# Rescheduling the last head group's attention stages against output unit 0, and splitting the final scaled store into three unequal column pieces

A Trainium2 kernel in raw Bass, reviewed for correctness before it was run.

## The reference

~~~python
import math
import jax
import jax.numpy as jnp
from jax import lax
import numpy as np
D_MODEL = 4096
BATCH = 1
SEQ = 256
DEPTH = 1
HEAD_DIM = 128
N_SB_HEADS = 16
N_DIL_HEADS = 16
SB_WIDTH = N_SB_HEADS * HEAD_DIM
DIL_WIDTH = N_DIL_HEADS * HEAD_DIM
MIX_WIDTH = SB_WIDTH + DIL_WIDTH
SPLIT_SIZES = (SB_WIDTH, SB_WIDTH, SB_WIDTH, SB_WIDTH, DIL_WIDTH, DIL_WIDTH, DIL_WIDTH, DIL_WIDTH)
IN_COLS = sum(SPLIT_SIZES)
SPLIT_POINTS = tuple(sum(SPLIT_SIZES[:i + 1]) for i in range(len(SPLIT_SIZES) - 1))
Q_BLOCK = 128
DIL_PAIRS = ((128, 1), (512, 4), (2048, 16))
ALIBI_MAX_BIAS = 8.0
EPS = 1e-6
kernel_name = 'hybrid_stickbreak_dilated_block'
def rmsnorm(x, g):
    xf = x.astype(jnp.float32)
    y = xf * lax.rsqrt(jnp.mean(xf * xf, axis=-1, keepdims=True) + EPS)
    return (y * g.astype(jnp.float32)).astype(x.dtype)
def split_heads(t, n_heads):
    b, s, _ = t.shape
    return t.reshape(b, s, n_heads, HEAD_DIM).transpose(0, 2, 1, 3)
def head_rmsnorm_merge(y, g):
    b, h, s, d = y.shape
    yf = y.astype(jnp.float32)
    yf = yf * lax.rsqrt(jnp.mean(yf * yf, axis=-1, keepdims=True) + EPS)
    return yf.transpose(0, 2, 1, 3).reshape(b, s, h * d) * g.astype(jnp.float32)
def alibi_slopes(n_heads):
    return jnp.exp2(-ALIBI_MAX_BIAS * jnp.arange(1, n_heads + 1, dtype=jnp.float32) / n_heads)
def stick_breaking_attention(q, k, v):
    b, h, s, d = q.shape
    nb = s // Q_BLOCK
    inv_sqrt_d = 1.0 / math.sqrt(d)
    kf = k.astype(jnp.float32)
    vf = v.astype(jnp.float32)
    qb = q.astype(jnp.float32).reshape(b, h, nb, Q_BLOCK, d).transpose(2, 0, 1, 3, 4)
    k_pos = jnp.arange(s)
    def one_block(args):
        qi, blk = args
        z = jnp.einsum('bhqd,bhkd->bhqk', qi, kf) * inv_sqrt_d
        q_pos = blk * Q_BLOCK + jnp.arange(Q_BLOCK)
        mask = k_pos[None, :] < q_pos[:, None]
        log_beta = jax.nn.log_sigmoid(z)
        log_one_minus = jnp.where(mask, jax.nn.log_sigmoid(-z), 0.0)
        suffix = lax.cumsum(log_one_minus, axis=3, reverse=True) - log_one_minus
        a = jnp.where(mask, jnp.exp(log_beta + suffix), 0.0)
        return jnp.einsum('bhqk,bhkd->bhqd', a, vf)
    out = lax.map(one_block, (qb, jnp.arange(nb)))
    return out.transpose(1, 2, 0, 3, 4).reshape(b, h, s, d)
def dilated_branch(q, k, v, slopes, window, dilation):
    b, h, s, d = q.shape
    n = window // dilation
    L = s // dilation
    Lp = -(-L // n) * n
    nb = Lp // n
    inv_sqrt_d = 1.0 / math.sqrt(d)
    def to_local(t):
        t = t.astype(jnp.float32).reshape(b, h, L, dilation, d).transpose(0, 1, 3, 2, 4)
        t = jnp.pad(t, ((0, 0), (0, 0), (0, 0), (0, Lp - L), (0, 0)))
        return t.reshape(b, h, dilation, nb, n, d)
    def with_prev(t):
        prev = jnp.pad(t, ((0, 0), (0, 0), (0, 0), (1, 0), (0, 0), (0, 0)))[:, :, :, :-1]
        return jnp.concatenate([prev, t], axis=4)
    ql = to_local(q)
    kw = with_prev(to_local(k))
    vw = with_prev(to_local(v))
    qi = jnp.arange(n)[:, None]
    ki = jnp.arange(2 * n)[None, :] - n
    steps = qi - ki
    blk = jnp.arange(nb)[:, None, None]
    valid = (steps >= 0)[None] & (steps <= n)[None] & ((blk * n + ki[None]) >= 0)
    dist = (steps * dilation).astype(jnp.float32)
    sc = jnp.einsum('bhrnqd,bhrnkd->bhrnqk', ql, kw) * inv_sqrt_d
    sc = sc - slopes[None, :, None, None, None, None] * dist
    sc = jnp.where(valid, sc, -jnp.inf)
    m = jnp.max(sc, axis=-1, keepdims=True)
    p = jnp.exp(sc - m)
    den = jnp.sum(p, axis=-1, keepdims=True)
    num = jnp.einsum('bhrnqk,bhrnkd->bhrnqd', p, vw)
    def from_local(t):
        x_dim = t.shape[-1]
        t = t.reshape(b, h, dilation, Lp, x_dim)[:, :, :, :L]
        return t.transpose(0, 1, 3, 2, 4).reshape(b, h, s, x_dim)
    return from_local(num), from_local(den), from_local(m)
def dilated_attention(q, k, v):
    slopes = alibi_slopes(q.shape[1])
    parts = [dilated_branch(q, k, v, slopes, w, r) for (w, r) in DIL_PAIRS]
    m_all = parts[0][2]
    for part in parts[1:]:
        m_all = jnp.maximum(m_all, part[2])
    num = sum(pn * jnp.exp(pm - m_all) for (pn, _, pm) in parts)
    den = sum(pd * jnp.exp(pm - m_all) for (_, pd, pm) in parts)
    return num / den
def setup_inputs(seed: int = 0) -> dict:
    key = jax.random.key(seed)
    ks = jax.random.split(key, 10)
    x = jax.random.normal(ks[0], (BATCH, SEQ, D_MODEL), jnp.float32)
    c = jax.random.normal(ks[1], (BATCH, D_MODEL), jnp.float32)
    w_ada = jax.random.normal(ks[2], (DEPTH, D_MODEL, 3 * D_MODEL), jnp.float32) * D_MODEL ** -0.5
    b_ada = 0.01 * jax.random.normal(ks[3], (DEPTH, 3 * D_MODEL), jnp.float32)
    g_norm = 1.0 + 0.1 * jax.random.normal(ks[4], (DEPTH, D_MODEL), jnp.float32)
    w_in = jax.random.normal(ks[5], (DEPTH, D_MODEL, IN_COLS), jnp.float32) * D_MODEL ** -0.5
    g_sb = 1.0 + 0.1 * jax.random.normal(ks[6], (DEPTH, SB_WIDTH), jnp.float32)
    g_dil = 1.0 + 0.1 * jax.random.normal(ks[7], (DEPTH, DIL_WIDTH), jnp.float32)
    w_out = jax.random.normal(ks[8], (DEPTH, MIX_WIDTH, D_MODEL), jnp.float32) * MIX_WIDTH ** -0.5
    g_final = 1.0 + 0.1 * jax.random.normal(ks[9], (D_MODEL,), jnp.float32)
    return {'x': x, 'c': c, 'w_ada': w_ada, 'b_ada': b_ada, 'g_norm': g_norm,
            'w_in': w_in, 'g_sb': g_sb, 'g_dil': g_dil, 'w_out': w_out, 'g_final': g_final}
def reference(x, c, w_ada, b_ada, g_norm, w_in, g_sb, g_dil, w_out, g_final):
    cs = jax.nn.silu(c.astype(jnp.float32))
    for layer in range(DEPTH):
        mod = cs @ w_ada[layer].astype(jnp.float32) + b_ada[layer].astype(jnp.float32)
        shift, scale, gate = jnp.split(mod, 3, axis=-1)
        h = rmsnorm(x, g_norm[layer]).astype(jnp.float32) * (1.0 + scale[:, None, :]) + shift[:, None, :]
        proj = jnp.einsum('bsd,de->bse', h.astype(x.dtype), w_in[layer])
        sb_q, sb_k, sb_v, sb_z, dl_q, dl_k, dl_v, dl_z = jnp.split(proj, SPLIT_POINTS, axis=-1)
        y_sb = stick_breaking_attention(split_heads(sb_q, N_SB_HEADS), split_heads(sb_k, N_SB_HEADS),
                                        split_heads(sb_v, N_SB_HEADS))
        y_sb = head_rmsnorm_merge(y_sb, g_sb[layer]) * jax.nn.silu(sb_z.astype(jnp.float32))
        y_dl = dilated_attention(split_heads(dl_q, N_DIL_HEADS), split_heads(dl_k, N_DIL_HEADS),
                                 split_heads(dl_v, N_DIL_HEADS))
        y_dl = head_rmsnorm_merge(y_dl, g_dil[layer]) * jax.nn.silu(dl_z.astype(jnp.float32))
        y = jnp.concatenate([y_sb, y_dl], axis=-1).astype(x.dtype)
        out = jnp.einsum('bse,ed->bsd', y, w_out[layer])
        x = x + (gate[:, None, :] * out.astype(jnp.float32)).astype(x.dtype)
    return rmsnorm(x, g_final)
_drawn_inputs = setup_inputs
def setup_inputs(seed=0):
    import zlib
    import numpy as np
    out = dict(_drawn_inputs(seed))
    spreads = {}
    factors = {'b_ada': 4.867}
    for name, (base, spread) in spreads.items():
        noise = np.random.default_rng([zlib.crc32(name.encode()), seed]).standard_normal(out[name].shape)
        drawn = base * np.exp(spread * noise) if base else spread * noise
        out[name] = jnp.asarray(drawn.astype(out[name].dtype))
    for name, factor in factors.items():
        out[name] = (out[name] * factor).astype(out[name].dtype)
    return out
~~~

## The kernel before

This version passed the check below.

Parts that the change does not touch are left out, as marked.

~~~python
from contextlib import ExitStack
import numpy as np
import concourse.bass as bass
from concourse import mybir
F32 = mybir.dt.float32
F32R = mybir.dt.float32r
BF16 = mybir.dt.bfloat16
I32 = mybir.dt.int32
ALU = mybir.AluOpType
ACT = mybir.ActivationFunctionType
AX = mybir.AxisListType
P = 128
S = 256
SB = S // P
D = 4096
KC = D // P
HEADS = 32
SB_HEADS = 16
HG = 4
GW = HG * P
GROUPS = HEADS // HG
SB_GROUPS = SB_HEADS // HG
PARTS = 4
UNITS = 3
TK = 4
TPU = KC // TK
TILE = TK * GW
RING = 4
PHASES = D // GW
ADA_TILES = 2 * TPU
ORDER = [("q", 0)] + [("z", G) for G in range(GROUPS)] + [("k", 0), ("v", 0)]
Z0, NZ = 1, GROUPS
PHASE = "a" * (ADA_TILES - len(ORDER) + 1) + "w" + "aw" * (len(ORDER) - 1)
LAST = "wwwwgwwgwwgwwgw"
assert PHASE.count("a") == ADA_TILES and PHASE.count("w") == LAST.count("w") == len(ORDER)
assert len(PHASE) % RING == len(LAST) % RING == RING - 1
FIRST_ENTRIES = ADA_TILES
PHASE_USES = len(PHASE)
LAST_BASE = FIRST_ENTRIES + (PHASES - 1) * (PHASE_USES + 1)
LAST_USES = FIRST_ENTRIES + (PHASES - 1) * PHASE_USES
SKIPPED = PHASES
WIDE = [[2, 5, 8, 11], [2, 5, 8, 11], [2, 5, 8, 11]]
NARROW = [[3, 8], [4], [4]]
WIDE_GROUPS = SB_GROUPS + 1
OUT_UNITS = D // GW
WIDE_GATES = sum(len(u) for u in WIDE)
NARROW_GATES = sum(len(u) for u in NARROW)
WIDE_ENTRIES = UNITS * TPU + WIDE_GATES
NARROW_ENTRIES = UNITS * TPU + NARROW_GATES
PROJ_BASE = LAST_BASE + len(LAST) + 1
NARROW_BASE = PROJ_BASE + (WIDE_GROUPS - 1) * WIDE_ENTRIES
OUT_BASE = NARROW_BASE + (GROUPS - WIDE_GROUPS) * NARROW_ENTRIES
assert all(n % RING == 0 for n in (FIRST_ENTRIES, LAST_BASE, WIDE_ENTRIES, NARROW_ENTRIES, PROJ_BASE))
GATE_LAST = LAST.count("g") // 2
GATE_WIDE = WIDE_GATES // 2
GATE_NARROW = NARROW_GATES // 2
GATE_BASE_NARROW = GATE_LAST + (WIDE_GROUPS - 1) * GATE_WIDE
assert GATE_BASE_NARROW + (GROUPS - WIDE_GROUPS) * GATE_NARROW == KC
KEYS = 3 * P
VW = P + 1
EPS = 1e-6
INV_SQRT_D = float(P) ** -0.5
SLOPES = [2.0 ** (-8.0 * (h + 1) / (HEADS - SB_HEADS)) for h in range(HEADS - SB_HEADS)]
MASKED = -1.0e30
WINDOW = 128
ACC_PER_GROUP = 2 * HG + SB
ACC_AT = [0, HG, 2 * HG]
ACC_FIRST = 2 * 3
OUT_ACC = ACC_FIRST + (GROUPS - 1) * ACC_PER_GROUP
TILES_FIRST = 3 * (TPU - 1)
W_FIRST = TPU * len(ORDER)
OUT_TILES = TILES_FIRST + (GROUPS - 1) * UNITS * (TPU - 1)
MASK_STEPS = 14
def build(nc, x, c, w_ada, b_ada, g_norm, w_in, g_sb, g_dil, w_out, g_final, out):
    x_rows = x.rearrange("o (s p) d -> p (o s) d", p=P)
    out_rows = out.rearrange("o (s p) d -> p (o s) d", p=P)
    ada_rows = w_ada.rearrange("l (k p) e -> (l k) p e", p=P)
    ada_tiles = w_ada.rearrange("l (t k p) e -> (l t) p k e", p=P, k=TK)
    in_tiles = w_in.rearrange("l (t k p) e -> (l t) p k e", p=P, k=TK)
    out_tiles = w_out.rearrange("l (t k p) e -> (l t) p k e", p=P, k=TK)
    with ExitStack() as ctx:
        def sb(name, shape, dt=F32):
            return ctx.enter_context(nc.sbuf_tensor(name, shape, dt))
        def sem(name):
            return ctx.enter_context(nc.semaphore(name))
        act_split = sb("act_split", [P, KC, 2 * S], F32R)
        act_t = sb("act_t", [P, KC, S])
        xnew = act_t[:, :, :].rearrange("p k s -> p (k s)").rearrange("p (s d) -> p s d", s=SB)
        ring = sb("ring", [P, RING, TILE])
        w_hi = sb("w_hi", [P, 2, TK, GW], F32R)
        w_lo = sb("w_lo", [P, 2, TK, GW], F32R)
        ada_acc = sb("ada_acc", [P, D])
        mod_acc = ada_acc[:, :].rearrange("p (j kk a e) -> p j kk a e", j=2, kk=2, a=2)
        heads_in = sb("heads_in", [P, 4, HG * S])
# ... lines 95 to 142 left out
        acc = ctx.enter_context(nc.psum_tensor("acc", [P, 4, 512], F32))
        att = ctx.enter_context(nc.psum_tensor("att", [P, 4, 512], F32))
# ... lines 145 to 239 left out
        def _(sp):
            def tile(slot, src):
                sp.dma_start(ring[:, slot, :].rearrange("p (k e) -> p k e", k=TK), src).then_inc(raw_ready[slot], 16)
            def gate(slot, k, half):
                lo = 2 * D + half * (D // 2)
                sp.dma_start(ring[:, slot, :], ada_rows[k, :, lo:lo + D // 2]).then_inc(raw_ready[slot], 16)
            def in_col(g_part, g_rest, t):
                return g_part * (PARTS * SB_HEADS * P) + g_rest * GW + t * SB_HEADS * P
            for n in range(ADA_TILES):
                if n >= RING:
                    sp.wait_ge(ring_used, n - RING + 1)
                tile(n % RING, ada_tiles[n // 2, :, :, n % 2 * D:n % 2 * D + GW])
            def order_col(r):
                name, G = ORDER[r]
                return in_col(G // SB_GROUPS, G % SB_GROUPS, "qkvz".index(name))
            with sp.Fori(1, PHASES) as j:
                for e, kind in enumerate(PHASE):
                    sp.wait_ge(ring_used, j * PHASE_USES + FIRST_ENTRIES - PHASE_USES + freed(e))
                    if kind == "a":
                        n = positions("a", PHASE).index(e)
# ... lines 260 to 263 left out
            for e, kind in enumerate(LAST):
                sp.wait_ge(ring_used, LAST_USES + freed(e))
                if kind == "w":
                    col = order_col(positions("w", LAST).index(e))
# ... lines 268 to 271 left out
            def group(g, wide, part, rest):
                ng = 0
                for t in range(UNITS):
                    i = 0
                    for e in range(TPU + len(gates_at(wide, t))):
                        n = unit_entry(wide, t) + e
                        sp.wait_ge(ring_used, group_uses(g, wide) + freed(n))
                        if e in gates_at(wide, t):
                            first = (GATE_WIDE, GATE_LAST - GATE_WIDE) if wide else (
                                GATE_NARROW, GATE_BASE_NARROW - WIDE_GROUPS * GATE_NARROW)
                            gate(n % RING, g * first[0] + first[1] + ng // 2, ng % 2)
                            ng += 1
                        else:
                            tile(n % RING, in_tiles[i, :, :, bass.ds(in_col(part, rest, t), GW)])
                            i += 1
            with sp.Fori(1, SB_GROUPS) as g:
                group(g, True, 0, g)
            group(SB_GROUPS, True, 1, 0)
            with sp.Fori(WIDE_GROUPS, GROUPS) as g:
                group(g, False, 1, g - SB_GROUPS)
            def out_piece(v):
                sp.dma_start(g_final_row[:, :], g_final[bass.ds(v * GW, GW)].rearrange("(o e) -> o e", o=1)
                             .to_broadcast([P, GW])).then_inc(xg_ready, 16)
                sp.wait_ge(split_lo, 2 * TPU)
                sp.dma_start(xnew[:, :, bass.ds(v * GW, GW)], x_rows[:, :, bass.ds(v * GW, GW)]).then_inc(xg_ready, 16)
            def out_unit(v, first=False):
                for e in range(TPU):
                    sp.wait_ge(ring_used, v * TPU + OUT_BASE - SKIPPED + e - RING + 1)
                    sp.dma_start(ring[:, e % RING, :].rearrange("p (k e) -> p k e", k=TK),
                                 out_tiles[e, :, :, bass.ds(v * GW, GW)]).then_inc(raw_ready[e % RING], 16)
                    if e == 0 and not first:
                        if not isinstance(v, int) or v > 1:
                            sp.wait_ge(gained, v * SB - SB)
                        out_piece(v - 1)
            out_unit(0, first=True)
            out_unit(1)
            with sp.Fori(1, OUT_UNITS // 2) as i:
                out_unit(i * 2)
                out_unit(i * 2 + 1)
            sp.wait_ge(gained, (OUT_UNITS - 1) * SB)
            out_piece(OUT_UNITS - 1)
            for n in range(2):
                sp.wait_ge(scaled_v, n + 1)
                sp.dma_start(out_rows[:, 0, n * D // 2:(n + 1) * D // 2], xnew[:, 0, n * D // 2:(n + 1) * D // 2]).then_inc(out_done, 16)
                sp.wait_ge(scaled_s, n + 1)
                sp.dma_start(out_rows[:, 1, n * D // 2:(n + 1) * D // 2], xnew[:, 1, n * D // 2:(n + 1) * D // 2]).then_inc(out_done, 16)
            sp.wait_ge(out_done, 64)
        @block.gpsimd
        def _(pool):
            pool.memset(ident[:, :], 0.0).then_inc(ident_ready, 1)
            pool.wait_ge(ident_ready, 1)
            pool.affine_select(out=ident[:, :], in_=ident[:, :], compare_op=ALU.not_equal, fill=1.0, base=0,
                               pattern=[[-1, P]], channel_multiplier=1).then_inc(ident_ready, 1)
            for a, dq in ((0, 0), (1, P), (2, 0)):
                pool.iota(pos_t[:, a * P:(a + 1) * P], pattern=[[1, P]], base=dq, channel_multiplier=-1)
                pool.iota(pos_n[:, a * P:(a + 1) * P], pattern=[[-1, P]], base=dq, channel_multiplier=1).then_inc(pos_ready, 1)
            pool.memset(ones[:, :], 1.0)
            for h, s in enumerate(SLOPES):
                pool.memset(slope[:, h:h + 1], s)
            pool.memset(minus_half[:, :, :], -0.5).then_inc(ident_ready, 1)
            pool.wait_ge(ident_ready, 3)
            for s in range(SB):
                pool.wait_ge(x_squared, s + 1)
                pool.tensor_scalar(x_sum[:, s:s + 1], x_sum[:, s:s + 1], 1.0 / D, EPS, ALU.mult, ALU.add).then_inc(x_stat, 1)
                pool.wait_ge(x_stat, 3 * s + 1)
                pool.tensor_tensor(x_sum[:, s:s + 1], x_sum[:, s:s + 1], minus_half[:, 0, 0:1], ALU.pow).then_inc(x_stat, 1)
                pool.wait_ge(x_stat, 3 * s + 2)
                if s:
                    pool.wait_ge(x_turned, TPU)
                pool.tensor_scalar(diag[:, :], ident[:, :], x_sum[:, s:s + 1], None, ALU.mult).then_inc(x_stat, 1)
            def act_lo(i, n):
                pool.wait_ge(split_hi, n + 1)
# ... lines 344 to 349 left out
            def z_adds(j, u):
                for s in range(SB):
                    n = (u - NZ) * SB + s + 1
                    pool.wait_ge(z_part_taken, j * (NZ * SB) + n)
                    if isinstance(j, int) and j == 1:
                        pool.wait_ge(zeroed, 1)
                    else:
# ... lines 357 to 361 left out
            def z_silu(u):
                pool.wait_ge(sigma_ready, u + 1)
                pool.tensor_tensor(z_set(u), z_set(u), z_sums[u], ALU.mult).then_inc(z_ready, 1)
            act_lo(0, 0)
            for u in range(NZ):
# ... lines 367 to 391 left out
            pool.wait_ge(tail_step, 2)
            pool.tensor_tensor(out_rstd[:, :], out_sum[:, :], minus_half[:, 0, :], ALU.pow).then_inc(out_rstd_ready, 1)
        @block.scalar
        def _(act):
# ... lines 396 to 405 left out
            for s in range(SB):
# ... lines 407 to 414 left out
                if s == 0:
                    act.dma_start(x_half, x_rows[:, 1, :]).then_inc(x_ready, 16)
            def hi(slot, m, m1):
                act.activation(w_hi[:, m1, :, :].rearrange("p k e -> p (k e)"), ring[:, slot, :], ACT.Copy).then_inc(hi_ready, 1)
            def split(g, wide, t, i, ahead=False):
                done = g * (UNITS * (TPU - 1)) + TILES_FIRST - UNITS * (TPU - 1) + (UNITS if ahead else t) * (TPU - 1)
                if i >= 2:
# ... lines 422 to 445 left out
            def h_hi(j):
                act.wait_ge(h_ready, j + 1)
                act.activation(act_split[:, bass.ds(j * TK, TK), 0:S], act_t[:, bass.ds(j * TK, TK), :], ACT.Copy).then_inc(split_hi, 1)
            def y_hi(i):
                if i == 0:
                    act.wait_ge(acc_done, OUT_ACC)
                act.wait_ge(y_taken, HG * (i + 1))
                act.activation(act_split[:, i * TK:(i + 1) * TK, 0:S], act_t[:, i * TK:(i + 1) * TK, :], ACT.Copy).then_inc(split_hi, 1)
            def probs_job(G, stick, j):
                act.wait_ge(scores_ready, G * HG + j + 1) if stick else None
                if stick:
                    if j >= 2:
# ... lines 458 to 500 left out
            def phase(j, par):
                h_hi(j - 1)
                for r in range(len(ORDER)):
# ... lines 504 to 518 left out
                    if isinstance(j, int) and j == PHASES and r == 2:
                        act.wait_ge(zeroed, 2)
                        act.dma_start(ada_acc[0:1, :], b_ada[:, 2 * D:3 * D]).then_inc(gate_seeded, 16)
                    if isinstance(j, int) and j == PHASES and 0 <= r - 3 - Z0 < NZ:
                        z_sigma(r - 3 - Z0)
            def z_sigma(u):
# ... lines 525 to 532 left out
            act.wait_ge(raw_ready[0], landed(PROJ_BASE))
            hi(0, 0, 0)
            z_sigma(NZ - 1)
            act.wait_ge(ones_set, 1)
            def group(g, wide, stick):
                G = g - 1
                for t in range(UNITS):
                    for i in range(TPU):
                        if t or i:
                            split(g, wide, t, i)
                        if t and i == 0:
                            take(g, t - 1)
                        if i >= 1:
                            job(G, stick, t, i - 1)
                split(g, wide, 0, 0, ahead=True)
            with act.Fori(1, WIDE_GROUPS) as g:
                group(g, True, True)
            with act.Fori(WIDE_GROUPS, GROUPS) as g:
                group(g, False, False)
            G = GROUPS - 1
            for i in range(TPU):
                if i:
                    out_split(0, i)
                if i < TPU - 1:
                    y_hi(i)
                if i in (1, 2):
                    probs_job(G, False, 2 * i - 2)
                    probs_job(G, False, 2 * i - 1)
                if i == 4:
                    for j in range(HG):
                        square_job(G, j)
            for j in range(HG):
                y_job(G, j)
            y_hi(TPU - 1)
            def gate_copy(v, par):
                act.wait_ge(gate_ready, v + 1)
                act.wait_ge(acc_taken, v * SB + OUT_ACC - SB)
                act.activation(gate_row[:, par, :], att[:, 2 + par, :], ACT.Copy).then_inc(gate_copied, 1)
            def square_res(v):
                for s in range(SB):
                    act.wait_ge(res_ready, v * SB + s + 1)
                    act.activation(squares[:, s, :], res[:, s, :], ACT.Square,
                                   accum_out=out_sums[:, s, bass.ds(v, 1)]).then_inc(res_squared, 1)
            def out_unit(v, par):
                for i in range(TPU):
                    out_split(v, i)
                    if i == 0:
                        gate_copy(v - 1, 1 - par)
                    if i == 3:
                        square_res(v - 1)
            out_unit(1, 1)
            with act.Fori(1, OUT_UNITS // 2) as i:
                out_unit(i * 2, 0)
                out_unit(i * 2 + 1, 1)
            gate_copy(OUT_UNITS - 1, 1)
            square_res(OUT_UNITS - 1)
            act.wait_ge(out_rstd_ready, 1)
            for n in range(2):
                act.activation(xnew[:, 1, n * D // 2:(n + 1) * D // 2], xnew[:, 1, n * D // 2:(n + 1) * D // 2],
                               ACT.Copy, scale=out_rstd[:, 1:2]).then_inc(scaled_s, 1)
        @block.vector
        def _(dve):
            dve.wait_ge(pos_ready, 3)
            steps = [0]
            def step(ins):
                ins.then_inc(mask_step, 1)
                steps[0] += 1
                dve.wait_ge(mask_step, steps[0])
            low4, low16 = tmp[0].bitcast(I32), tmp[1].bitcast(I32)
            f0, f1 = tmp[2], tmp[3]
            step(dve.tensor_scalar(low4, pos_t, 3, None, ALU.bitwise_and))
            step(dve.tensor_scalar(low16, pos_t, 15, None, ALU.bitwise_and))
            step(dve.tensor_scalar(f0, low4, 0.0, None, ALU.is_equal))
            step(dve.scalar_tensor_tensor(f1, low16, 0.0, f0, ALU.is_equal, ALU.add))
            step(dve.scalar_tensor_tensor(f0, pos_t, float(WINDOW), f1, ALU.is_le, ALU.add))
            step(dve.scalar_tensor_tensor(count_t[:, :], pos_t, 0.0, f0, ALU.is_ge, ALU.mult))
            step(dve.tensor_scalar(causal_t[:, :], pos_t, 0.0, None, ALU.is_gt))
            step(dve.tensor_scalar(stop_mask[:, :], pos_n, 0.0, None, ALU.is_le))
            step(dve.tensor_scalar(low4, pos_n, 3, None, ALU.bitwise_and))
            step(dve.tensor_scalar(f0, low4, 0.0, None, ALU.is_equal))
            step(dve.scalar_tensor_tensor(f1, pos_n, float(WINDOW), f0, ALU.is_le, ALU.max))
            step(dve.scalar_tensor_tensor(f0, pos_n, 0.0, f1, ALU.is_ge, ALU.mult))
            step(dve.tensor_scalar(f1, f0, -MASKED, MASKED, ALU.mult, ALU.add))
            step(dve.tensor_tensor(dist_mask[:, :], f1, pos_n, ALU.subtract))
            assert steps[0] == MASK_STEPS
# ... lines 618 to 622 left out
            dve.wait_ge(vec_copied, 1)
            dve.tensor_tensor(c_t[:, :], c_t[:, :], vec_t[:, 0:KC], ALU.mult).then_inc(c_ready, 1)
            dve.wait_ge(c_ready, 1)
            def ada(slot, j, par, n):
# ... lines 627 to 638 left out
                ins.then_inc(ring_used, 1)
            def lo(slot, par):
                dve.tensor_tensor(w_lo[:, par, :, :].rearrange("p k e -> p (k e)"), ring[:, slot, :],
                                  w_hi[:, par, :, :].rearrange("p k e -> p (k e)").bitcast(F32), ALU.subtract).then_inc(ring_used, 1)
            def modulate(j):
# ... lines 644 to 647 left out
                dve.scalar_tensor_tensor(mul_t[:, :], mod_t[:, 1, :], 1.0, vec_t[:, bass.ds(j * TK + KC, TK)],
                                         ALU.add, ALU.mult).then_inc(mod_ready, 1)
                dve.wait_ge(mod_ready, j * 2 + 2)
                for k in range(TK):
                    chunk = act_t[:, bass.ds(j * TK + k, 1), :].rearrange("p o s -> p (o s)")
                    ins = dve.tensor_scalar(chunk, chunk, mul_t[:, k:k + 1], mod_t[:, 0, k:k + 1], ALU.mult, ALU.add)
                ins.then_inc(h_ready, 1)
            def split(g, wide, t, i, ahead=False):
                m = UNITS * TPU if ahead else t * TPU + i
                dve.wait_ge(hi_ready, g * (UNITS * TPU) + W_FIRST - UNITS * TPU + m + 1)
# ... lines 658 to 665 left out
            def phase(j, par):
                n = r = 0
                for e, kind in enumerate(PHASE):
# ... lines 669 to 676 left out
                    else:
                        dve.wait_ge(hi_ready, j * len(ORDER) + r + 1 - len(ORDER))
                        lo(e % RING, (r + 1 + par) % 2)
                        r += 1
# ... lines 681 to 685 left out
            def gate_tile(slot, k, half):
                cols = ada_acc[:, half * (D // 2):(half + 1) * (D // 2)]
                dve.scalar_tensor_tensor(cols, ring[:, slot, :], c_t[:, bass.ds(k, 1)], cols, ALU.mult, ALU.add).then_inc(ring_used, 1)
            nw = ng = 0
            for e, kind in enumerate(LAST):
                if kind == "w":
                    dve.wait_ge(hi_ready, (PHASES - 1) * len(ORDER) + nw + 1)
                    lo(e % RING, (nw + 1) % 2)
                    nw += 1
# ... lines 695 to 704 left out
            for b in range(2):
                dve.tensor_scalar(q_t[:, 2 * b:2 * b + 2, :].rearrange("p j s -> p (j s)"), acc[:, b, :], INV_SQRT_D, None,
                                  ALU.mult).then_inc(acc_taken, 1)
            dve.wait_ge(acc_done, 4)
            for b in range(2):
# ... lines 710 to 726 left out
            def take(g, t):
                if t < 2:
                    dst = (q_t, k_t)[t]
                    for j in range(HG):
                        dve.wait_ge(cross_ready, g * (2 * HG) + t * HG + j + 1 - 2 * HG)
                        if t == 0:
                            dve.scalar_tensor_tensor(dst[:, j, :], acc[:, j, 0:S], INV_SQRT_D, dst[:, j, :],
                                                     ALU.mult, ALU.add).then_inc(acc_taken, 1)
                        else:
                            dve.tensor_tensor(dst[:, j, :], acc[:, j, 0:S], dst[:, j, :], ALU.add).then_inc(acc_taken, 1)
                else:
                    for s in range(SB):
                        dve.wait_ge(acc_done, acc_before(g, t) + s + 1)
                        dve.tensor_copy(v_ones[:, s, :, 0:P], acc[:, s, :].rearrange("p (j e) -> p j e", j=HG)).then_inc(acc_taken, 1)
            def probs_job(G, stick, j):
                if stick:
                    dve.wait_ge(keep_ready, G * HG + j + 1)
                    dve.tensor_tensor_scan(left[:, j % 2, 0:P][:, ::-1], keep[:, j % 2, 0:P][:, ::-1],
                                           stop_mask[:, 0:P][:, ::-1], 1.0, ALU.mult, ALU.max)
                    dve.tensor_tensor_scan(left[:, j % 2, P + 1:KEYS + 1][:, ::-1], keep[:, j % 2, P:KEYS][:, ::-1],
                                           stop_mask[:, P:KEYS][:, ::-1], 1.0, ALU.mult, ALU.max).then_inc(left_ready, 1)
                    dve.wait_ge(left_ready, G * HG + j + 1)
                    dve.tensor_tensor(probs[:, j, 0:P], probs[:, j, 0:P], left[:, j % 2, 1:P + 1], ALU.mult)
                    dve.tensor_tensor(probs[:, j, P:KEYS], probs[:, j, P:KEYS], left[:, j % 2, P + 2:KEYS + 2],
                                      ALU.mult).then_inc(probs_a, 1)
                else:
                    n = G * HG - SB_HEADS + j
                    dve.wait_ge(scores_ready, G * HG + j + 1)
                    dve.scalar_tensor_tensor(probs[:, j, :], dist_mask[:, :], slope[:, bass.ds(n, 1)], att[:, j, 0:KEYS],
                                             ALU.mult, ALU.add).then_inc(biased, 1)
                    dve.wait_ge(biased, n + 1)
                    dve.tensor_reduce(neg_max[:, j, 0:1], probs[:, j, 0:P], AX.X, ALU.max, negate=True)
                    dve.tensor_reduce(neg_max[:, j, 1:2], probs[:, j, P:KEYS], AX.X, ALU.max, negate=True).then_inc(max_ready, 1)
            def turned_job(G, stick, j):
                dve.wait_ge(probs_turned, G * HG + j + 1)
                dve.tensor_tensor(probs_t[:, j, :], att[:, j, 0:KEYS], (causal_t if stick else count_t)[:, :],
                                  ALU.mult).then_inc(probs_t_ready, 1)
            def variance_job(G, stick):
                dve.wait_ge(y_squared, G * HG + HG)
                if stick:
                    dve.tensor_scalar(sums[:, :, :], sums[:, :, :], 1.0 / P, EPS, ALU.mult, ALU.add).then_inc(var_ready, 1)
                    return
                n = G * 2 - 2 * SB_GROUPS
# ... lines 770 to 772 left out
                dve.wait_ge(den_step, n + 1)
                dve.scalar_tensor_tensor(den_sq[:, :, :], dens[:, :, :], EPS, dens[:, :, :], ALU.mult, ALU.mult).then_inc(den_step, 1)
                dve.wait_ge(den_step, n + 2)
                dve.scalar_tensor_tensor(sums[:, :, :], sums[:, :, :], 1.0 / P, den_sq[:, :, :], ALU.mult, ALU.add).then_inc(var_ready, 1)
            def norm_job(G, j):
                if j == 0:
# ... lines 779 to 785 left out
            def job(G, stick, t, n):
                if t == 0 and n < HG:
                    probs_job(G, stick, n)
                elif t == 1 and n < HG:
                    turned_job(G, stick, n)
                elif t == 2 and n == 2:
                    variance_job(G, stick)
                elif t == 2 and n in (3, 4):
                    norm_job(G, 2 * n - 6)
                    norm_job(G, 2 * n - 5)
            def group(g, wide, stick):
                G = g - 1
                for t in range(UNITS):
                    m = 0
                    for i in range(TPU):
                        if t or i:
                            split(g, wide, t, i)
                        if t and i == 0:
                            take(g, t - 1)
                        if i >= 1:
                            job(G, stick, t, i - 1)
                        while m < len(gates_at(wide, t)) and (
                                i == TPU - 1 or weight_entry(wide, t, i + 1) > unit_entry(wide, t) + gates_at(wide, t)[m]):
                            gate(g, wide, t, m)
                            m += 1
                split(g, wide, 0, 0, ahead=True)
                take(g, 2)
            with dve.Fori(1, WIDE_GROUPS) as g:
                group(g, True, True)
            with dve.Fori(WIDE_GROUPS, GROUPS) as g:
                group(g, False, False)
            G = GROUPS - 1
            for i in range(TPU):
                if i:
                    out_split(0, i)
                if i in (1, 2):
                    probs_job(G, False, 2 * i - 2)
                    probs_job(G, False, 2 * i - 1)
                if i == 3:
                    for j in range(HG):
                        turned_job(G, False, j)
                if i == 4:
                    variance_job(G, False)
                if i == 5:
                    for j in range(HG):
                        norm_job(G, j)
            dve.wait_ge(split_hi, 2 * TPU)
            dve.wait_ge(split_lo, 2 * TPU - 1)
            k = (TPU - 1) * TK
            dve.tensor_tensor(act_split[:, k:KC, S:2 * S], act_t[:, k:KC, :], act_split[:, k:KC, 0:S].bitcast(F32),
                              ALU.subtract).then_inc(split_lo, 1)
            def finish(v, par):
                dve.wait_ge(gate_copied, v + 1)
                dve.wait_ge(xg_ready, v * 32 + 32)
                if not isinstance(v, int) or v:
                    dve.wait_ge(res_squared, v * SB)
                    dve.wait_ge(gained, v * SB)
                cols = bass.ds(v * GW, GW)
                for s in range(SB):
                    dve.wait_ge(acc_done, v * SB + OUT_ACC + s + 1)
                    dve.tensor_tensor(res[:, s, :], acc[:, 2 * par + s, :], gate_row[:, par, :], ALU.mult).then_inc(acc_taken, 1)
                for s in range(SB):
                    dve.wait_ge(acc_taken, v * SB + OUT_ACC + s + 1)
                    dve.tensor_tensor(res[:, s, :], res[:, s, :], xnew[:, s, cols], ALU.add).then_inc(res_ready, 1)
                for s in range(SB):
                    dve.wait_ge(res_ready, v * SB + s + 1)
                    dve.tensor_tensor(xnew[:, s, cols], res[:, s, :], g_final_row[:, :], ALU.mult).then_inc(gained, 1)
            def out_unit(v, par):
                for i in range(TPU):
                    out_split(v, i)
                    if i == 1:
                        finish(v - 1, 1 - par)
            out_unit(1, 1)
            with dve.Fori(1, OUT_UNITS // 2) as i:
                out_unit(i * 2, 0)
                out_unit(i * 2 + 1, 1)
            finish(OUT_UNITS - 1, 1)
            dve.wait_ge(res_squared, OUT_UNITS * SB)
            dve.reduce_sum(out_sum[:, :], out_sums[:, :, :], AX.X).then_inc(tail_step, 1)
            dve.wait_ge(tail_step, 1)
            dve.tensor_scalar(out_sum[:, :], out_sum[:, :], 1.0 / D, EPS, ALU.mult, ALU.add).then_inc(tail_step, 1)
            dve.wait_ge(out_rstd_ready, 1)
            dve.wait_ge(gained, OUT_UNITS * SB)
            for n in range(2):
                dve.tensor_scalar(xnew[:, 0, n * D // 2:(n + 1) * D // 2], xnew[:, 0, n * D // 2:(n + 1) * D // 2],
                                  out_rstd[:, 0:1], None, ALU.mult).then_inc(scaled_v, 1)
        @block.tensor
        def _(pe):
            pe.wait_ge(ident_ready, 3)
            pe.wait_ge(vec_ready, 96)
            pe.transpose(att[:, 1, 0:2 * KC], bias_rows[:, :], ident[0:2 * KC, 0:2 * KC])
            pe.transpose(att[:, 0, 0:3 * KC], vec_rows[:, :], ident[0:3 * KC, 0:3 * KC]).then_inc(vec_turned, 1)
            for s in range(SB):
                pe.wait_ge(x_stat, 3 * (s + 1))
                for b in range(TPU):
                    n = s * TPU + b
                    if n >= 4:
                        pe.wait_ge(x_copied, n - 3)
                    for k in range(TK):
                        kc = b * TK + k
                        mm = pe.matmul(acc[:, b % 4, k * P:(k + 1) * P], x_half[:, kc * P:(kc + 1) * P], diag[:, :],
                                       start=True, stop=True)
                    mm.then_inc(x_turned, 1)
            def turned_tile(i, w, last):
                for kk in range(TK):
                    k = i * TK + kk
                    for e in range(HG):
                        pe.matmul(acc[:, e, :], w_hi[:, w, kk, e * P:(e + 1) * P], act_split[:, k, :],
                                  start=(k == 0), stop=False, skip_group_check=True)
                        mm = pe.matmul(acc[:, e, 0:S], w_lo[:, w, kk, e * P:(e + 1) * P], act_split[:, k, 0:S],
                                       start=False, stop=(k == KC - 1), skip_group_check=True)
                        if last and kk == TK - 1:
                            mm.then_inc(acc_done, 1)
                if not last:
                    mm.then_inc(tile_done, 1)
            def rows_tile(i, w, last, bank):
# ... lines 902 to 989 left out
            def scores(g):
# ... lines 991 to 996 left out
                for j in range(HG):
                    pe.matmul(att[:, j, 0:P], q_t[:, j, 0:P], k_t[:, j, 0:P], start=True, stop=True)
                    pe.matmul(att[:, j, P:KEYS], q_t[:, j, P:S], k_t[:, j, :], start=True, stop=True).then_inc(scores_ready, 1)
            def turn_probs(G, stick):
                for j in range(HG):
                    if stick:
# ... lines 1003 to 1008 left out
            def values(G):
                for j in range(HG):
                    pe.wait_ge(probs_t_ready, G * HG + j + 1)
                    pe.matmul(att[:, j, 0:VW], probs_t[:, j, 0:P], v_ones[:, 0, j, :], start=True, stop=True)
                    pe.matmul(att[:, j, VW:2 * VW], probs_t[:, j, P:2 * P], v_ones[:, 0, j, :], start=True, stop=False)
                    pe.matmul(att[:, j, VW:2 * VW], probs_t[:, j, 2 * P:KEYS], v_ones[:, 1, j, :], start=False, stop=True).then_inc(y_ready, 1)
            def turn_y(G):
                pe.wait_ge(y_normed, G * HG + HG)
                for j in range(HG):
                    for s in range(SB):
                        mm = pe.transpose(att[:, j // 2, (j % 2) * S + s * P:(j % 2) * S + (s + 1) * P], y_nat[:, j, s, :], ident[:, :])
                    mm.then_inc(y_turned, 1)
            def group(g, wide, stick):
                unit(g, wide, 0)
                turn_probs(g - 1, stick)
                unit(g, wide, 1)
                values(g - 1)
                unit(g, wide, 2)
                scores(g)
            scores(0)
            pe.wait_ge(ones_set, 1)
            with pe.Fori(1, WIDE_GROUPS) as g:
                group(g, True, True)
            with pe.Fori(WIDE_GROUPS, GROUPS) as g:
                group(g, False, False)
            G = GROUPS - 1
            def out_unit(v, par, first=False):
                pe.wait_ge(acc_taken, OUT_ACC if first else v * SB + OUT_ACC - SB)
                for i in range(TPU):
                    if first and i == 4:
                        turn_probs(G, False)
                    if first and i == 5:
                        values(G)
                    if i == TPU - 1:
                        if first:
                            turn_y(G)
                        else:
                            pe.wait_ge(gate_copied, v - 1) if not isinstance(v, int) or v > 1 else None
                        pe.matmul(att[:, 2 + par, :], ones[:, :], ada_acc[:, bass.ds(v * GW, GW)], start=True, stop=True).then_inc(gate_ready, 1)
                    pe.wait_ge(ring_used, v * TPU + OUT_BASE - SKIPPED + i + 1)
                    if first:
                        pe.wait_ge(split_lo, TPU + i + 1)
                    rows_tile(i, i % 2, i == TPU - 1, 2 * par)
            out_unit(0, 0, first=True)
            out_unit(1, 1)
            with pe.Fori(1, OUT_UNITS // 2) as i:
                out_unit(i * 2, 0)
                out_unit(i * 2 + 1, 1)
_INS = ["x", "c", "w_ada", "b_ada", "g_norm", "w_in", "g_sb", "g_dil", "w_out", "g_final"]
def kernel(**inputs):
    import concourse.bacc as bacc
    from concourse.bass_utils import run_bass_kernel_spmd
    nc = bacc.Bacc("TRN2", target_bir_lowering=False, num_devices=1, dynamic_dma_scratch_size=1024)
    arrays, args = {}, []
    for name in _INS:
        a = np.ascontiguousarray(inputs[name])
        arrays[f"in_{name}"] = a
        args.append(nc.dram_tensor(f"in_{name}", a.shape, mybir.dt.from_np(a.dtype), kind="ExternalInput").ap())
    shape = inputs["x"].shape
    args.append(nc.dram_tensor("out", shape, F32, kind="ExternalOutput").ap())
# ... lines 1069 to 1072 left out
~~~

## The change

The last head group's attention has no projection work left to hide behind, so it runs between the weight tiles of output unit 0. The change moves its probabilities, transposes, value products and normalisation to earlier or better matched tiles, and converts the finished y chunks to their high parts two at a time. The last group's y is then ready sooner for the final tile. The closing scale-and-store is cut into pieces of 1024, 1024 and 2048 columns, so the first store starts while the rest is still being scaled.

~~~diff
--- before.py
+++ after.py
@@ -69,8 +69,9 @@
 OUT_ACC = ACC_FIRST + (GROUPS - 1) * ACC_PER_GROUP
 TILES_FIRST = 3 * (TPU - 1)
 W_FIRST = TPU * len(ORDER)
 OUT_TILES = TILES_FIRST + (GROUPS - 1) * UNITS * (TPU - 1)
+STORES = [(0, D // 4), (D // 4, D // 2), (D // 2, D)]
 MASK_STEPS = 14
 def build(nc, x, c, w_ada, b_ada, g_norm, w_in, g_sb, g_dil, w_out, g_final, out):
     x_rows = x.rearrange("o (s p) d -> p (o s) d", p=P)
     out_rows = out.rearrange("o (s p) d -> p (o s) d", p=P)
@@ -309,14 +310,14 @@
                 out_unit(i * 2)
                 out_unit(i * 2 + 1)
             sp.wait_ge(gained, (OUT_UNITS - 1) * SB)
             out_piece(OUT_UNITS - 1)
-            for n in range(2):
+            for n, (lo, hi) in enumerate(STORES):
                 sp.wait_ge(scaled_v, n + 1)
-                sp.dma_start(out_rows[:, 0, n * D // 2:(n + 1) * D // 2], xnew[:, 0, n * D // 2:(n + 1) * D // 2]).then_inc(out_done, 16)
+                sp.dma_start(out_rows[:, 0, lo:hi], xnew[:, 0, lo:hi]).then_inc(out_done, 16)
                 sp.wait_ge(scaled_s, n + 1)
-                sp.dma_start(out_rows[:, 1, n * D // 2:(n + 1) * D // 2], xnew[:, 1, n * D // 2:(n + 1) * D // 2]).then_inc(out_done, 16)
-            sp.wait_ge(out_done, 64)
+                sp.dma_start(out_rows[:, 1, lo:hi], xnew[:, 1, lo:hi]).then_inc(out_done, 16)
+            sp.wait_ge(out_done, 2 * 16 * len(STORES))
         @block.gpsimd
         def _(pool):
             pool.memset(ident[:, :], 0.0).then_inc(ident_ready, 1)
             pool.wait_ge(ident_ready, 1)
@@ -552,14 +553,17 @@
             G = GROUPS - 1
             for i in range(TPU):
                 if i:
                     out_split(0, i)
-                if i < TPU - 1:
-                    y_hi(i)
-                if i in (1, 2):
-                    probs_job(G, False, 2 * i - 2)
-                    probs_job(G, False, 2 * i - 1)
+                if i == 1:
+                    for j in range(HG):
+                        probs_job(G, False, j)
+                if i < 3:
+                    y_hi(2 * i)
+                    y_hi(2 * i + 1)
                 if i == 4:
+                    y_hi(TPU - 2)
+                if i == 5:
                     for j in range(HG):
                         square_job(G, j)
             for j in range(HG):
                 y_job(G, j)
@@ -586,10 +590,10 @@
                 out_unit(i * 2 + 1, 1)
             gate_copy(OUT_UNITS - 1, 1)
             square_res(OUT_UNITS - 1)
             act.wait_ge(out_rstd_ready, 1)
-            for n in range(2):
-                act.activation(xnew[:, 1, n * D // 2:(n + 1) * D // 2], xnew[:, 1, n * D // 2:(n + 1) * D // 2],
+            for lo, hi in STORES:
+                act.activation(xnew[:, 1, lo:hi], xnew[:, 1, lo:hi],
                                ACT.Copy, scale=out_rstd[:, 1:2]).then_inc(scaled_s, 1)
         @block.vector
         def _(dve):
             dve.wait_ge(pos_ready, 3)
@@ -817,17 +821,16 @@
             G = GROUPS - 1
             for i in range(TPU):
                 if i:
                     out_split(0, i)
-                if i in (1, 2):
-                    probs_job(G, False, 2 * i - 2)
-                    probs_job(G, False, 2 * i - 1)
+                if i == 1:
+                    for j in range(HG):
+                        probs_job(G, False, j)
                 if i == 3:
                     for j in range(HG):
                         turned_job(G, False, j)
-                if i == 4:
+                if i == 5:
                     variance_job(G, False)
-                if i == 5:
                     for j in range(HG):
                         norm_job(G, j)
             dve.wait_ge(split_hi, 2 * TPU)
             dve.wait_ge(split_lo, 2 * TPU - 1)
@@ -865,11 +868,10 @@
             dve.wait_ge(tail_step, 1)
             dve.tensor_scalar(out_sum[:, :], out_sum[:, :], 1.0 / D, EPS, ALU.mult, ALU.add).then_inc(tail_step, 1)
             dve.wait_ge(out_rstd_ready, 1)
             dve.wait_ge(gained, OUT_UNITS * SB)
-            for n in range(2):
-                dve.tensor_scalar(xnew[:, 0, n * D // 2:(n + 1) * D // 2], xnew[:, 0, n * D // 2:(n + 1) * D // 2],
-                                  out_rstd[:, 0:1], None, ALU.mult).then_inc(scaled_v, 1)
+            for lo, hi in STORES:
+                dve.tensor_scalar(xnew[:, 0, lo:hi], xnew[:, 0, lo:hi], out_rstd[:, 0:1], None, ALU.mult).then_inc(scaled_v, 1)
         @block.tensor
         def _(pe):
             pe.wait_ge(ident_ready, 3)
             pe.wait_ge(vec_ready, 96)
@@ -1034,16 +1036,16 @@
             G = GROUPS - 1
             def out_unit(v, par, first=False):
                 pe.wait_ge(acc_taken, OUT_ACC if first else v * SB + OUT_ACC - SB)
                 for i in range(TPU):
+                    if first and i == 3:
+                        turn_probs(G, False)
                     if first and i == 4:
-                        turn_probs(G, False)
-                    if first and i == 5:
                         values(G)
+                    if first and i == 6:
+                        turn_y(G)
                     if i == TPU - 1:
-                        if first:
-                            turn_y(G)
-                        else:
+                        if not first:
                             pe.wait_ge(gate_copied, v - 1) if not isinstance(v, int) or v > 1 else None
                         pe.matmul(att[:, 2 + par, :], ones[:, :], ada_acc[:, bass.ds(v * GW, GW)], start=True, stop=True).then_inc(gate_ready, 1)
                     pe.wait_ge(ring_used, v * TPU + OUT_BASE - SKIPPED + i + 1)
                     if first:
~~~

## The check

The check is the build for the chip, then a run in the instruction-level simulator with its race detector on. The run must end, and the outputs must be finite and agree with the reference within bounds. The ways it can end:

A. it passes
B. a data race: two accesses to the same memory (SBUF, PSUM or DRAM) that nothing orders, a PSUM bank conflict among them
C. a semaphore race: a wait that different increments can meet, or an increment or clear that is not ordered with a wait and can change what the wait sees
D. deadlock or hang: instructions wait on each other for ever, whether the build finds the cycle, the simulator stops, or the run times out
E. NaN or inf turns up in an output or on the way
F. wrong values: finite, but they differ from the reference by more than the check allows
G. a read of memory that was never written or still holds another tile's data, or an access out of bounds
H. the build refuses the kernel: no space, an operand or instruction that the hardware rules do not allow, or a check of the builder such as low-precision accumulation
I. the chip stops the program with an error

## The review, before the run

The highest risk is a cycle among PE, ACT, DVE and Pool inside output unit 0. TPU is 8 and HG is 4.

**Order per engine in the new code.**
- ACT: y_hi 0,1; split 1, probs 0–3, y_hi 2,3; split 2, y_hi 4,5; split 3; split 4, y_hi 6; split 5, squares; splits 6 and 7; y_job; y_hi 7. Each y_hi runs once and in order, so `split_hi` still means what its waiters expect.
- DVE: split 1, probs 0–3; split 2; split 3, turned; split 4; split 5, variance, norms; splits 6 and 7; last low part.
- PE: tiles 0–2; turn_probs, tile 3; values, tiles 4 and 5; turn_y, tile 6; gate matmul, tile 7.

**Deadlock, edge by edge.**
- turn_probs needs the ACT exponentials. Those need `max_ready` from DVE's four probs jobs, which need only `scores_ready`, and scores precede output unit 0 on PE.
- turned_job waits for turn_probs. Tile 3 needs DVE split 3, which DVE issues before turned_job.
- values waits for `probs_t_ready`, and tile 4 does not hold it back.
- Squares need values, and ACT split 5 needs only tile 3 finished.
- Norms precede DVE split 6. PE needs that split only after turn_y, which itself waits for the norms.
- Tile 7 needs `split_lo` 16, reached through turn_y, y_job, y_hi 7 and DVE's last subtraction. None of these needs tile 6 or 7.

No cycle appears.

**Pool, which is hidden and unchanged.** It presumably computes the last group's pow between or after its act_lo steps. The old values ran after tile 4, whose wait `split_lo, TPU + i + 1` forced act_lo 0–4 ahead of that pow. The new order needs only act_lo 0–3 first. All y_hi 0–6 are issued before the squares, so no act_lo is starved. An order that finished before also finishes now. This is the place that deserves the least trust, because the lines are not shown.

**PSUM `att`.**
- turn_probs overwrites scores. Tile 2's `ring_used` wait already follows all DVE probs jobs, and hi 2 follows all ACT probs jobs.
- values overwrites bank j after `probs_t_ready` for j.
- turn_y writes banks 0 and 1 after `y_normed` reaches 32. That covers DVE's reads directly and ACT's squares through `y_squared`.
- The gate matmul writes bank 2 and still follows turn_y in PE order. y_job reads banks 0 and 1 only. The skill page "PSUM — Partial Sum Buffer" treats a bank and quadrant as the conflict unit, and nothing else touches bank 2 then.
- rows_tile uses `acc` banks 0 and 1 throughout, so the interleaved `att` groups do not clear its bits.

**`act_split`.** The early y_hi writes come after `act.wait_ge(acc_done, OUT_ACC)` in y_hi(0), so projection reads are over. Each later y_hi writes its own chunk and waits for `HG * (i + 1)`.

**`probs`, `neg_max`.** Both are indexed by j, so four jobs in a row share nothing. Earlier readers finished before scores(7).

**variance then norm with no split between.** The variance increments `var_ready`. norm_job has its own wait at j == 0, so adjacency should add no hazard.

**Tail.** Three pieces cover 0–4096 without overlap. DVE and ACT each increment three times, and SP waits for 1, 2 and 3. Six stores give 96, and the wait is `2 * 16 * len(STORES)` = 96. ACT reads the same columns after the same `out_rstd_ready` wait.

**Names.** `lo, hi` rebind the helper `hi` in the scalar body and `lo` in the vector body. Both loops come last, after every use of the helpers has been traced, so the rebinding is harmless. In the sync body, `gate` has its own local `lo`.

**Numerics, shapes, space.** Operations and operands are unchanged apart from column ranges, and there are no new buffers.

A 92%, B 3%, C 1%, D 3%, E 0.2%, F 0.4%, G 0.1%, H 0.2%, I 0.1%.

Forecast: A

## The result

The version passed the check.

## Which parts matter

Each of these was run through the same check:

- the change without its part at lines 313 to 318 (from `for n in range(2):`) of the kernel before: failed with a data race ("RaceCondition: Single-core race (core 0) / READ(act_t) without proper synchronization with prior op WRITE(act_t) which is DVE instruction #1319, but this READ is only synchronized with DVE instructions through #1318. The current op is SDMA packets on HWDGE queue of SP (qSPDynamicHW) engines 0,1,2,3,4,5,6,7,8,9,10,11,12,13,14,15 (#528 on engine 0). / Prior Instruction I-4953 : DVE TensorScalarPtr out=[dt.float32@act_t_set+1024:[[8192, 128], [1, 1024]]] in=[dt.float32@act_t_set+1024:[[8192, 128], [1, 1024]], dt.float32@out_rstd_set:[[2, 128], [1, 1]]] op0=")
- the change without its part at lines 869 to 1045 (from `for n in range(2):`) of the kernel before: deadlocked ("DeadlockException: Deadlock detected! / simulate(): machine quiescent with 5 timeline(s) still parked — deadlock: /   core 0 I-10578: parked on SemWait { wait: SyncWait { sync_type: semaphore, id: 97, ant_name: Some("barrier_Pool_Activation_PE_DVE_SP_release"), wait_mode: sem_ge_imm, wait_value: Some(1), wait_reg: None }, receive_overhead_ns: 4 }")

## Why

**Scope of the evidence.** The full version passed. Two runs with a part left out show what the store pieces depend on. No run isolates the ACT and DVE reordering.

**The closing store: one count, three loops.** DVE, ACT and SP now loop over the same `STORES`: columns 0–1024, 1024–2048 and 2048–4096. SP's `sp.wait_ge(scaled_v, n + 1)` proves that at least the first n + 1 pieces of row block 0 are scaled, and `scaled_s` does the same for row block 1. Each store reads piece n only. The final wait, 2 × 16 × 3 = 96, equals the six stores' total, so no partial count of `out_done` is relied on.

**SP left at two halves: a data race.** The first store then reads columns 0–2047 after one increment of `scaled_v`, which covers only columns 0–1023. The tool names a DVE write at `act_t_set+1024` of 1024 elements, which is the second piece. The read is synchronised "only" through the instruction before it. The wait was met; it no longer meant what the store needed.

**Lines 869 to 1045 left out: a deadlock.** This part holds the DVE scaling loop and the PE reordering together.
- In code order, SP's loop over three pieces reaches `sp.wait_ge(scaled_v, n + 1)` with n = 2 after four stores.
- DVE's old loop increments `scaled_v` twice and then its program ends. SP therefore waits for an increment that nobody issues.
- The printed timeline is parked on a release semaphore named for all five engines, and five timelines are parked. This fits four engines at the closing barrier with SP at its wait, although the message does not print SP's wait.

If that barrier is the closing one, output unit 0 had finished in that run, since every engine's program ends after it. The old PE order with the new ACT and DVE order would then not be the cause. This is an inference; that mixture was not run by itself.

**The reordered attention.** Each PE stage sits where the tiles before it do not need work that DVE does after that stage.
- `turn_probs` comes before tile 3, and DVE's `turned_job` comes after split 3. Tiles 0–2 need only splits up to 2.
- `values` comes before tile 4, and DVE's variance and norms come after split 5.
- `turn_y` comes before tile 6 and waits for `y_normed` 7 × 4 + 4 = 32. DVE reaches those norms before split 6.

A large enough slip of position would close a cycle. With `turn_probs` before tile 5, PE would first meet tile 4. Tile 4 needs DVE split 4, and in DVE's code split 4 stands behind `turned_job`, which waits for `turn_probs`. With `values` before tile 7, tile 6 would need split 6, which stands behind the variance, which waits for the squares of those values. Neither was run.

**PSUM.** `turn_probs` overwrites the scores. PE has by then passed tile 2's `ring_used` wait, and DVE issues split 2 after all four probability jobs. `turn_y` writes banks 0 and 1 after all the norms, and the gate matmul follows it in PE order into bank 2.

**Names.** The loops `for lo, hi in STORES` replace the helpers `hi` (ACT) and `lo` (DVE), but only at the end of each body, after the last helper call. An earlier place would leave later calls with an integer (not run).

**Not settled.** Pool's order for the last group and the waits inside `y_job`, `square_job` and `out_split` are in lines left out. The pass shows that they hold; the printed code does not show how. No time gained is shown.

## On a chip

The pass does not say whether the new schedule is faster on a chip. The skill page "DMA: Bandwidth & Descriptors" puts the half-efficiency knee near 860 KB, and by the code's sizes the two 1024-column pieces are 512 KiB per store, so the earlier start is bought with smaller transfers. No chip run is shown.

## The review in hindsight

The forecast was right. Two steps decided it: the edge-by-edge walk through output unit 0, and the tail count, "DVE and ACT each increment three times, and SP waits for 1, 2 and 3. Six stores give 96". Both runs with a part left out touch the agreement that the count checks. One breaks it by reading more columns than the count covers, the other most likely by stopping at two increments.

The review put its least trust in Pool's hidden order and gave the tail one short paragraph. The first run shows that the tail is tightly coupled, and by the code's counts a correct version needs SP and DVE changed together. The review said the pieces cover the range without overlap, but did not spell out that the increments that store n waits for must cover every column that it reads. Its figures imply this, so it is an omission in the explanation and not an error. The statements on Pool began with a marked presumption and rest in part on lines left out, as the review said.

## What to carry to other kernels

When a change re-cuts a buffer that one engine produces and another stores, check two things: that increments and waits agree in number, and that the increments the n-th store waits for cover every column it reads. In the runs above, a coarser reader against finer increments gave a data race, and the mixture in which DVE gave two increments against three waits ended in a deadlock. A message parked at a common barrier may only show the engines that have finished, so look for the engine that has not arrived.
